# A change to a kernel

A Trainium2 kernel in Tile for eight cores. Each change is traced through the code before it is run; then its result is given, and at the end why.

## The inputs

From the reference program:

~~~python
D_MODEL = 1024
BATCH = 1
SEQ = 512
DEPTH = 2
HEAD_DIM = 64
N_HEADS = D_MODEL // HEAD_DIM
MOBA_HEADS = N_HEADS // 4
DIL_HEADS = N_HEADS - MOBA_HEADS
SB_HEAD_DIM = 128
SB_HEADS = D_MODEL // SB_HEAD_DIM
MOBA_BLOCK = 256
MOBA_TOPK = 3
DILATED_PAIRS = ((128, 1), (512, 4), (2048, 16))
Q_BLOCK = 128
SB_GROUP_BLOCKS = 8
SB_CUM = 64
FFN_DIM = ((8 * D_MODEL // 3 + 127) // 128) * 128
CONV_WIDTH = 3
ROPE_THETA = 10000.0
LN_EPS = 1e-5
N_EVEN = (DEPTH + 1) // 2
N_ODD = DEPTH // 2
DEEPNORM_ALPHA = (2 * DEPTH) ** 0.25
DEEPNORM_BETA = (8 * DEPTH) ** -0.25
kernel_name = "hybrid_moba_dilated_stickbreak_convffn"
_drawn_inputs = setup_float32
def setup_float32(seed: int = 0) -> dict:
    key = jax.random.key(0)
    ks = jax.random.split(key, 20)
    D, F = D_MODEL, FFN_DIM
    sd = D ** -0.5
    def qkv_weight(k0, n):
        a, b, c = jax.random.split(k0, 3)
        wq = jax.random.normal(a, (n, D, D), jnp.float32) * sd
        wk = jax.random.normal(b, (n, D, D), jnp.float32) * sd
        wv = jax.random.normal(c, (n, D, D), jnp.float32) * sd * DEEPNORM_BETA
        return jnp.concatenate([wq, wk, wv], axis=-1)
    return {
        "x": jax.random.normal(ks[0], (BATCH, SEQ, D), jnp.float32),
        "w_qkv_ab": qkv_weight(ks[1], N_EVEN),
        "w_o_ab": jax.random.normal(ks[2], (N_EVEN, D, D), jnp.float32) * sd * DEEPNORM_BETA,
        "w_qkv_c": qkv_weight(ks[3], N_ODD),
        "w_o_c": jax.random.normal(ks[4], (N_ODD, D, D), jnp.float32) * sd * DEEPNORM_BETA,
        "ln_mix_g": 1.0 + 0.02 * jax.random.normal(ks[5], (DEPTH, D), jnp.float32),
        "ln_mix_b": 0.02 * jax.random.normal(ks[6], (DEPTH, D), jnp.float32),
        "w_up": jax.random.normal(ks[7], (DEPTH, D, 2 * F), jnp.float32) * sd * DEEPNORM_BETA,
        "conv_w": jax.random.normal(ks[8], (DEPTH, CONV_WIDTH, 2 * F), jnp.float32) * CONV_WIDTH ** -0.5,
        "conv_b": 0.01 * jax.random.normal(ks[9], (DEPTH, 2 * F), jnp.float32),
        "w_down": jax.random.normal(ks[10], (DEPTH, F, D), jnp.float32) * F ** -0.5 * DEEPNORM_BETA,
        "ln_ffn_g": 1.0 + 0.02 * jax.random.normal(ks[11], (DEPTH, D), jnp.float32),
        "ln_ffn_b": 0.02 * jax.random.normal(ks[12], (DEPTH, D), jnp.float32),
    }
def setup_float32(seed=0):
    import zlib
    import numpy as np
    out = dict(_drawn_inputs(seed))
    spreads = {}
    factors = {'conv_b': 29.443}
    for name, (base, spread) in spreads.items():
        noise = np.random.default_rng([zlib.crc32(name.encode()), seed]).standard_normal(out[name].shape)
        drawn = base * np.exp(spread * noise) if base else spread * noise
        out[name] = __import__('jax').numpy.asarray(drawn.astype(out[name].dtype))
    for name, factor in factors.items():
        out[name] = (out[name] * factor).astype(out[name].dtype)
    return out
def setup_inputs():
    return {k: jnp.asarray(v).astype(jnp.bfloat16) for k, v in setup_float32(0).items()}
~~~

## The kernel

This version passes the check below.

~~~python
import numpy as np
import ml_dtypes
from concourse import mybir, bass
import concourse.tile as tile
BF = mybir.dt.bfloat16
F32 = mybir.dt.float32
ACT = mybir.ActivationFunctionType
ALU = mybir.AluOpType
AX = mybir.AxisListType
G8 = [list(range(8))]
S, D, F = 512, 1024, 2816
FS = F // 8
ALPHA = float((2 * 2) ** 0.25)
EPS = 1e-5
NEG = -1.0e30
def input_shard_spec():
    return {}
def _tables():
    bf = ml_dtypes.bfloat16
    ident = np.eye(128, dtype=np.float32)
    rot = np.zeros((128, 128), np.float32)
    for h in range(2):
        for d in range(32):
            rot[h * 64 + d + 32, h * 64 + d] = -1.0
            rot[h * 64 + d, h * 64 + d + 32] = 1.0
    jj = np.arange(128)
    tri = np.where(jj[:, None] >= jj[None, :], -1.0, 0.0)
    ones = np.full((128, 128), -1.0)
    strict = np.where(jj[:, None] < jj[None, :], 0.0, NEG)
    mean = np.full((128, 128), 1.0 / D)
    cst = np.stack([ident, rot, tri, ones, strict, mean], 1).astype(bf)
    diff = 384 + np.arange(128)[:, None] - np.arange(512)[None, :]
    causal = diff >= 0
    cnt = ((diff <= 128) & causal).astype(np.int32) + (causal & (diff % 4 == 0)) + (causal & (diff % 16 == 0))
    lg = np.where(cnt > 0, np.log(np.maximum(cnt, 1).astype(np.float64)), NEG)
    hi = lg.astype(np.float32).astype(bf)
    lo = np.where(cnt > 0, lg - hi.astype(np.float64), 0.0).astype(np.float32).astype(bf)
    dil = np.stack([hi, lo], 1)
    mob = np.stack([np.where(causal, 0.0, NEG).astype(bf), np.zeros((128, 512), bf)], 1)
    masks = np.stack([mob, mob] + [dil] * 6, 0)
    inv = 1.0 / (10000.0 ** (np.arange(0, 64, 2, dtype=np.float32) / 64.0))
    ang = np.arange(S, dtype=np.float32)[None, :] * inv.astype(np.float32)[:, None]
    c = np.tile(np.cos(ang), (4, 1)).astype(np.float32)
    s = np.tile(np.sin(ang), (4, 1)).astype(np.float32)
    rope = np.stack([c, s], 1)
    return cst, masks, rope
def kernel(tc, ins, outs):
    import contextlib
    nc = tc.nc
    cst_np, mask_np, rope_np = _tables()
    cst_d = nc.inline_tensor(cst_np, name="cst_tab")
    mask_d = nc.inline_tensor(mask_np, name="mask_tab")
    rope_d = nc.inline_tensor(rope_np, name="rope_tab")
    x_in = ins["x"]
    out = outs[0]
    NOSYNC = mybir.DependencyInfo(mybir.DependencyClass.NoSync, mybir.DependencyReason.DATA)
    SYNC = mybir.DependencyInfo(mybir.DependencyClass.Sync, mybir.DependencyReason.DATA)
    with contextlib.ExitStack() as es:
        cp = es.enter_context(tc.sbuf_pool(name="const", bufs=1))
        wp = es.enter_context(tc.sbuf_pool(name="weights", bufs=1))
        ap = es.enter_context(tc.sbuf_pool(name="acts", bufs=1))
        w2p = es.enter_context(tc.sbuf_pool(name="work", bufs=2))
        w3p = es.enter_context(tc.sbuf_pool(name="work3", bufs=3))
        psu = es.enter_context(tc.psum_pool(name="psu", bufs=5))
        pso = es.enter_context(tc.psum_pool(name="pso", bufs=2))
        pss = es.enter_context(tc.psum_pool(name="pss", bufs=1))
        def psum_u(name, shape=(128, 512), dt=F32):
            return psu.tile(list(shape), dt, name=name, tag="u")
        cst = cp.tile([128, 6, 128], BF, name="cst")
        xall = ap.tile([128, 2, 8 * 512], BF, name="xall", tag="xall")
        xn = xall[:, 0, :].rearrange("p (t d) -> p t d", t=4)
        xo = ap.tile([64, D], BF, name="xo")
        mask = cp.tile([128, 2, 512], BF, name="mask")
        rope = cp.tile([128, 2, 512], F32, name="rope")
        nc.sync.dma_start(out=cst[:], in_=cst_d[:, :, :])
        for t in range(4):
            nc.sync.dma_start(out=xn[:, t, :], in_=x_in[0, t * 128:(t + 1) * 128, :])
        pid = nc.sync.partition_id()
        wqkv, wo, wup, wdn = [None] * 2, [None] * 2, [None] * 2, [None] * 2
        def dma(after=None, **kw):
            d = nc.sync.dma_start(**kw)
            if after is not None:
                tc.add_manual_dep(d.ins, after.ins.name, SYNC, reason="load gate")
            return d
        def load_wqkv(l, after=None, rope_first=None):
            src = ins["w_qkv_ab"] if l == 0 else ins["w_qkv_c"]
            w = wp.tile([128, 8, 3, 128], BF, name=f"wqkv{l}")
            for j in range(3):
                dma(after, out=w[:, :, j, :],
                    in_=src[0, :, bass.ds(pid * 128 + j * D, 128)].rearrange("(c p) n -> p c n", p=128))
                if j == 0 and rope_first is not None:
                    rope_first()
            wqkv[l] = w
        def load_wo(l, after=None):
            src = ins["w_o_ab"] if l == 0 else ins["w_o_c"]
            w = wp.tile([128, 8, D], BF, name=f"wo{l}", tag=f"wo{l}")
            for h in range(4):
                dma(after, out=w[:, 2 * h:2 * h + 2, :],
                    in_=src[0, 256 * h:256 * h + 256, :].rearrange("(c p) n -> p c n", p=128))
            wo[l] = w
        def load_wup(l, after=(None, None)):
            w = wp.tile([128, 8, 2, FS], BF, name=f"wup{l}")
            for j in range(2):
                dma(after[j], out=w[:, :, j, :],
                    in_=ins["w_up"][l, :, bass.ds(pid * FS + j * F, FS)].rearrange("(c p) n -> p c n", p=128))
            wup[l] = w
        def load_wdn(l, after=None):
            w = wp.tile([128, 3, D], BF, name=f"wdn{l}")
            dma(after, out=w[:, 0:2, :], in_=ins["w_down"][l, bass.ds(pid * FS, 256), :].rearrange("(j p) d -> p j d", p=128))
            dma(after, out=w[0:96, 2, :], in_=ins["w_down"][l, bass.ds(pid * FS + 256, 96), :])
            wdn[l] = w
        load_wqkv(0, rope_first=lambda: dma(out=rope[:], in_=rope_d[:, :, :]))
        dma(out=mask[:], in_=mask_d[bass.ds(pid, 1), :, :, :].rearrange("o p a b -> (o p) a b"))
        for h in range(2):
            dma(out=xo[32 * h:32 * h + 32, :], in_=x_in[0, bass.ds(pid * 32 + 256 * h, 32), :])
        prow = cp.tile([8, D], BF, name="prow")
        for i, n in enumerate(["ln_mix_g", "ln_mix_b", "ln_ffn_g", "ln_ffn_b"]):
            dma(out=prow[2 * i:2 * i + 2, :], in_=ins[n][:, :])
        crow = cp.tile([16, FS], BF, name="crow")
        for j in range(2):
            dma(out=crow[6 * j:6 * j + 6, :],
                in_=ins["conv_w"][:, :, bass.ds(pid * FS + j * F, FS)].rearrange("l j f -> (l j) f"))
            dma(out=crow[12 + 2 * j:14 + 2 * j, :], in_=ins["conv_b"][:, bass.ds(pid * FS + j * F, FS)])
        load_wo(0)
        ident = cst[:, 0, :]
        rot = cst[:, 1, :]
        tri = cst[:, 2, :]
        mones = cst[:, 3, :]
        strict = cst[:, 4, :]
        mean_w = cst[:, 5, :]
        one_t = cp.tile([128, 1], F32, name="one_t")
        nc.vector.memset(one_t[:], 1.0)
        warm = cp.tile([128, 512], BF, name="warm")
        nc.vector.memset(warm[:], 0.0)
        vpad = ap.tile([128, 4, 4, 64], BF, name="vpad")
        nc.gpsimd.memset(vpad[:], 0.0)
        qpad = ap.tile([128, 2, 512], BF, name="qpad")
        nc.gpsimd.memset(qpad[:], 0.0)
        def warmup(n, name):
            ps = psum_u(f"warm_{name}")
            for _ in range(n):
                nc.tensor.matmul(ps[:], lhsT=warm[:, 0:128], rhs=warm[:], start=True, stop=True)
        tab = {"pre": None, "name": None, "used": []}
        def table(name):
            if tab["name"] == name:
                return
            pre = nc.scalar.preload_act_table_set(name)
            for u in tab["used"]:
                tc.add_manual_dep(pre.ins, u.name, NOSYNC, reason="act table")
            tab.update(pre=pre, name=name, used=[])
        def act(o, i, func, **kw):
            table("silu_and_others" if func == ACT.Silu else "natural_log_exp_and_others")
            a_ = nc.scalar.activation(o, i, func, **kw)
            tc.add_manual_dep(a_.ins, tab["pre"].ins.name, NOSYNC, reason="act table")
            tab["used"].append(a_.ins)
            return a_
        table("natural_log_exp_and_others")
        warmup(6, "w0")
        xT = xall[:, 1, :].rearrange("p (c t) -> p c t", c=8)
        for c in range(8):
            pt = psum_u(f"xt{c}", dt=BF)
            for t in range(4):
                nc.tensor.transpose(pt[:, t * 128:(t + 1) * 128], xn[:, t, c * 128:(c + 1) * 128], ident)
            if c % 2 == 0:
                nc.vector.tensor_copy(xT[:, c, :], pt[:])
            else:
                nc.scalar.copy(xT[:, c, :], pt[:])
        par = cp.tile([128, 8, 8], F32, name="par")
        cpm = cp.tile([128, 3, 16], F32, name="cpm")
        parb = cp.tile([128, 8, 8], BF, name="parb")
        gb = cp.tile([128, 8, 8, 32], BF, name="gb")
        ub = [[ap.tile([128, 514], BF, name=f"ub{c}{j}") for j in range(2)] for c in range(3)]
        for c in range(3):
            for j in range(2):
                nc.gpsimd.memset(ub[c][j][:, 0:2], 0.0)
        res0 = [ap.tile([128, 8, 32], F32, name=f"res0{h}") for h in range(2)]
        def setup_params():
            pt = psum_u("xo_t", dt=BF)
            for c in range(8):
                nc.tensor.transpose(pt[:, c * 64:(c + 1) * 64], xo[:, c * 128:(c + 1) * 128], cst[0:64, 0, 0:64])
            pv_ = pt[:].rearrange("p (c h t) -> p c h t", c=8, h=2)
            for h in range(2):
                nc.scalar.mul(res0[h][:], pv_[:, :, h, :], ALPHA)
            pp = psum_u("pp_t", dt=BF)
            for c in range(8):
                nc.tensor.transpose(pp[:, c * 8:(c + 1) * 8], prow[:, c * 128:(c + 1) * 128], cst[0:8, 0, 0:8])
            for c in range(3):
                n = 128 if c < 2 else 96
                nc.tensor.transpose(pp[0:n, 64 + c * 16:80 + c * 16], crow[:, c * 128:c * 128 + n], cst[0:16, 0, 0:16])
            nc.vector.tensor_copy(par[:].rearrange("p a b -> p (a b)"), pp[:, 0:64])
            nc.vector.tensor_copy(cpm[:, 0:2, :].rearrange("p a b -> p (a b)"), pp[:, 64:96])
            nc.vector.tensor_copy(cpm[0:96, 2, :], pp[0:96, 96:112])
            nc.vector.tensor_copy(parb[:], par[:])
            for i in range(8):
                nc.gpsimd.tensor_copy(gb[:, i, :, :], par[:, :, i:i + 1].broadcast_to([128, 8, 32]))
        dgt = {}
        def conv_diags(l):
            c, n = 2, 96
            for j in range(2):
                for i in range(3):
                    d = cp.tile([128, 128], BF, name=f"dt{l}{j}{i}")
                    nc.vector.tensor_scalar(d[0:n, 0:n], ident[0:n, 0:n], cpm[0:n, c, 6 * j + 3 * l + i:6 * j + 3 * l + i + 1],
                                            None, op0=ALU.mult)
                    dgt[l, c, j, i] = d
        wrows = {}
        def weight_rows(name, w, gi, tiles):
            width = tiles[-1][1] + tiles[-1][2]
            t = cp.tile([2, width], BF, name=f"wr_{name}")
            ps = psum_u(f"wc_{name}")
            for i, (sl, _, n) in enumerate(tiles):
                for k in range(8):
                    nc.tensor.matmul(ps[0:n, 2 * i:2 * i + 2], lhsT=w[(slice(None), k) + sl], rhs=parb[:, k, gi:gi + 3:2],
                                     start=(k == 0), stop=(k == 7))
            cols = w2p.tile([128, 16], BF, name=f"wcs_{name}", tag="wcs")
            nt = len(tiles)
            if tiles[-1][2] == 128:
                nc.vector.tensor_copy(cols[:, 0:2 * nt], ps[:, 0:2 * nt])
            else:
                for i, (_, _, n) in enumerate(tiles):
                    nc.vector.tensor_copy(cols[0:n, 2 * i:2 * i + 2], ps[0:n, 2 * i:2 * i + 2])
            pr = psum_u(f"wt_{name}", (128, 1024), BF)
            for i, (_, c0, n) in enumerate(tiles):
                nc.tensor.transpose(pr[0:2, c0:c0 + n], cols[0:n, 2 * i:2 * i + 2], ident[0:n, 0:n])
            nc.scalar.copy(t[:], pr[0:2, 0:width])
            wrows[name] = t
        UPT = [((j, slice(c * 128, min(c * 128 + 128, FS))), j * FS + c * 128, 128 if c < 2 else 96)
               for j in range(2) for c in range(3)]
        QKT = [((j,), j * 128, 128) for j in range(3)]
        def a2a(dst, src, st):
            with tc.collective(replica_groups=G8, shared_outs=[dst], sems=1, stream=st) as cc:
                (r,) = cc.sems
                inc = cc.remote_dma_broadcast_einops(dst, src, remote_sem=r, rearrange="R p S f -> S p R f")
                cc.wait_inc(r, inc, acquire=[dst])
                return cc.last_trigger
        def allgather(dst, src, st):
            with tc.collective(replica_groups=G8, shared_outs=[dst], sems=1, stream=st) as cc:
                (r,) = cc.sems
                inc = cc.remote_dma_broadcast_einops(dst, src, remote_sem=r, repeat="R p f -> S p R f")
                cc.wait_inc(r, inc, acquire=[dst])
                return cc.last_trigger
        STR = ["sa", "sb"]
        def stats(tag, yb):
            sq = w2p.tile([128, 256], BF, name=f"sq_{tag}", tag="ln_sq")
            nc.scalar.activation(sq[:], yb[:], ACT.Square)
            st = pss.tile([128, 64], F32, name=f"st_{tag}", tag="s")
            for c in range(8):
                nc.tensor.matmul(st[:, 0:32], lhsT=mean_w, rhs=yb[:, c * 32:(c + 1) * 32], start=(c == 0), stop=(c == 7))
            for c in range(8):
                nc.tensor.matmul(st[:, 32:64], lhsT=mean_w, rhs=sq[:, c * 32:(c + 1) * 32], start=(c == 0), stop=(c == 7))
            nm = w2p.tile([128, 32], F32, name=f"nm_{tag}", tag="ln_nm")
            v = w2p.tile([128, 32], F32, name=f"v_{tag}", tag="ln_v")
            nc.vector.tensor_scalar(nm[:], st[:, 0:32], -1.0, None, op0=ALU.mult)
            nc.vector.tensor_tensor(v[:], nm[:], nm[:], op=ALU.mult)
            nc.vector.tensor_tensor(v[:], st[:, 32:64], v[:], op=ALU.subtract)
            nc.vector.tensor_scalar(v[:], v[:], 0.0, EPS, op0=ALU.max, op1=ALU.add)
            act(v[:], v[:], ACT.Ln)
            return nm, v
        def norm_send(tag, h, m_ps, rx, gi, bi):
            yb = w2p.tile([128, 256], BF, name=f"yb_{tag}", tag="ln_yb")
            yg = w2p.tile([128, 256], BF, name=f"yg_{tag}", tag="ln_yg")
            xg = w2p.tile([128, 8, 8, 32], BF, name=f"xg_{tag}", tag="xg")
            sg = w2p.tile([128, 8, 48], F32, name=f"sg_{tag}", tag="lsg")
            msg = w2p.tile([128, 48], F32, name=f"msg_{tag}", tag="msg")
            rxf = rx[:].rearrange("p a b -> p (a b)")
            nc.vector.tensor_tensor(yb[:], rxf, m_ps[:, 0:256], op=ALU.add)
            nc.vector.tensor_tensor(yg[:], yb[:], gb[:, gi, :, :].rearrange("p a b -> p (a b)"), op=ALU.mult)
            with tc.collective(replica_groups=G8, shared_outs=[xg[:], sg[:]], sems=2, stream=STR[h]) as cc:
                r1, r2 = cc.sems
                xgf = xg[:].rearrange("p r c t -> p r (c t)")
                inc = cc.remote_dma_broadcast_einops(xgf, yg[:], remote_sem=r1, repeat="R p f -> S p R f")
                cc.wait_inc(r1, inc, acquire=[xg[:]])
                nm, v = stats(tag, yb)
                rstd = msg[:, 0:32]
                act(rstd, v[:], ACT.Exp, scale=-0.5)
                act(msg[:, 32:48].bitcast(BF), v[:], ACT.Exp, scale=0.5)
                nc.vector.tensor_copy(msg[0:1, 32:48].bitcast(BF), nm[0:1, :])
                inc = cc.remote_dma_broadcast_einops(sg[:], msg[:], remote_sem=r2, repeat="R p f -> S p R f")
                trig = cc.last_trigger
                cc.wait_inc(r2, inc, acquire=[sg[:]])
            yf = w2p.tile([128, 8, 32], F32, name=f"yf_{tag}", tag="ln_yf")
            nc.vector.tensor_tensor(yf[:].rearrange("p a b -> p (a b)"), rxf, m_ps[:, 0:256], op=ALU.add)
            rn = w2p.tile([128, 8, 32], F32, name=f"rn_{tag}", tag=f"ln_rn{h}")
            def residual():
                bc = [128, 8, 32]
                nc.gpsimd.tensor_tensor(yf[:], yf[:], nm[:].unsqueeze(1).broadcast_to(bc), op=ALU.add)
                nc.gpsimd.tensor_tensor(yf[:], yf[:], rstd.unsqueeze(1).broadcast_to(bc), op=ALU.mult)
                nc.gpsimd.tensor_tensor(yf[:], yf[:], gb[:, gi, :, :], op=ALU.mult)
                nc.gpsimd.tensor_tensor(yf[:], yf[:], gb[:, bi, :, :], op=ALU.add)
                nc.gpsimd.tensor_scalar(rn[:], yf[:], ALPHA, None, op0=ALU.mult)
            return rn, (xg, sg), trig, residual
        def final_norm(tag, h, m_ps, rx, gi, bi):
            yb = w2p.tile([128, 256], BF, name=f"yb_{tag}", tag="ln_yb")
            yf = w2p.tile([128, 8, 32], F32, name=f"yf_{tag}", tag="ln_yf")
            rxf = rx[:].rearrange("p a b -> p (a b)")
            nc.vector.tensor_tensor(yb[:], rxf, m_ps[:, 0:256], op=ALU.add)
            nc.vector.tensor_tensor(yf[:].rearrange("p a b -> p (a b)"), rxf, m_ps[:, 0:256], op=ALU.add)
            nm, v = stats(tag, yb)
            bc = [128, 8, 32]
            rstd = w2p.tile([128, 32], F32, name=f"rs_{tag}", tag="ln_rs")
            act(rstd[:], v[:], ACT.Exp, scale=-0.5)
            nc.vector.tensor_tensor(yf[:], yf[:], nm[:].unsqueeze(1).broadcast_to(bc), op=ALU.add)
            nc.vector.tensor_tensor(yf[:], yf[:], gb[:, gi, :, :], op=ALU.mult)
            nc.vector.tensor_tensor(yf[:], yf[:], rstd[:].unsqueeze(1).broadcast_to(bc), op=ALU.mult)
            xb = w2p.tile([128, 8, 32], BF, name=f"xb_{tag}", tag="ln_xb")
            nc.vector.tensor_tensor(xb[:], yf[:], gb[:, bi, :, :], op=ALU.add)
            return xb
        def rstd_of(sg, n=128):
            return sg[0:n, :, 0:32]
        def out_proj(l, h, o_ps, res):
            oT = w2p.tile([128, 256], BF, name=f"oT{l}{h}", tag="oT")
            nc.vector.tensor_copy(oT[:, 0:128], o_ps[:, 0:128])
            nc.scalar.copy(oT[:, 128:256], o_ps[:, 128:256])
            oA = w2p.tile([128, 8, 32], BF, name=f"oA{l}{h}", tag="oA")
            trig = a2a(oA[:], oT[:].rearrange("p (s f) -> p s f", s=8), STR[h])
            m_ps = pso.tile([128, 512], F32, name=f"m{l}{h}", tag="o")
            for c in range(8):
                for r in range(8):
                    nc.tensor.matmul(m_ps[:, c * 32:(c + 1) * 32], lhsT=wo[l][:, r, c * 128:(c + 1) * 128], rhs=oA[:, r, :],
                                     start=(r == 0), stop=(r == 7))
            return m_ps, trig
        def ffn_up(l, h, xs):
            xg, sg = xs
            hT = w2p.tile([128, 3, 256], BF, name=f"hT{l}{h}", tag="hT")
            for c in range(3):
                n = 128 if c < 2 else 96
                pss_ = []
                for j in range(2):
                    ps = psum_u(f"up{l}{h}_{c}_{j}")
                    for k in range(8):
                        nc.tensor.matmul(ps[0:n, 0:256], lhsT=wup[l][:, k, j, c * 128:c * 128 + n], rhs=xg[:, :, k, :],
                                         start=(k == 0), stop=False)
                    pss_.append(ps)
                cvs = []
                for j in range(2):
                    ps = pss_[j]
                    nc.tensor.matmul(ps[0:n, 0:256], lhsT=wrows[f"up{l}"][:, j * FS + c * 128:j * FS + c * 128 + n],
                                     rhs=sg[0:2, :, 32:48].bitcast(BF), start=False, stop=True)
                    u = ub[c][j]
                    nc.vector.tensor_tensor(u[0:n, 2 + 256 * h:258 + 256 * h].rearrange("p (r t) -> p r t", r=8),
                                            ps[0:n, 0:256].rearrange("p (r t) -> p r t", r=8), rstd_of(sg, n), op=ALU.mult)
                    w0, w1, w2 = (cpm[0:n, c, 6 * j + 3 * l + i:6 * j + 3 * l + i + 1] for i in range(3))
                    us = [u[0:n, 256 * h + i:256 * h + i + 256] for i in range(3)]
                    if c == 2:
                        for i in range(3):
                            nc.tensor.matmul(ps[0:n, 256:512], lhsT=dgt[l, c, j, i][0:n, 0:n], rhs=us[i],
                                             start=(i == 0), stop=(i == 2))
                        cvs.append(ps[0:n, 256:512])
                    else:
                        t = w3p.tile([128, 256], F32, name=f"ct{l}{h}{c}{j}", tag="ct")
                        nc.scalar.mul(t[0:n, :], us[2], w2)
                        nc.vector.scalar_tensor_tensor(t[0:n, :], us[1], w1, t[0:n, :], op0=ALU.mult, op1=ALU.add)
                        nc.vector.scalar_tensor_tensor(t[0:n, :], us[0], w0, t[0:n, :], op0=ALU.mult, op1=ALU.add)
                        cvs.append(t[0:n, :])
                cg, cv = cvs
                g = w3p.tile([128, 256], F32, name=f"sg{l}{h}_{c}", tag="sg")
                act(g[0:n, :], cg, ACT.Silu, bias=cpm[0:n, c, 12 + l:13 + l])
                nc.vector.scalar_tensor_tensor(hT[0:n, c, :], cv, cpm[0:n, c, 14 + l:15 + l], g[0:n, :], op0=ALU.add, op1=ALU.mult)
            return hT
        def ffn_down(l, h, hT):
            sb = w2p.tile([128, 8, 8, 32], BF, name=f"sb{l}{h}", tag="sb")
            rb = w2p.tile([128, 8, 8, 32], BF, name=f"rb{l}{h}", tag="rb")
            for c2 in range(4):
                ps = psum_u(f"dn{l}{h}_{c2}")
                for ci in range(2):
                    c = 2 * c2 + ci
                    for j in range(3):
                        n = 128 if j < 2 else 96
                        nc.tensor.matmul(ps[:, ci * 256:(ci + 1) * 256], lhsT=wdn[l][0:n, j, c * 128:(c + 1) * 128],
                                         rhs=hT[0:n, j, :], start=(j == 0), stop=(j == 2))
                src = ps[:].rearrange("p (c s t) -> p s c t", c=2, s=8)
                if c2 % 2 == 0:
                    nc.scalar.copy(sb[:, :, 2 * c2:2 * c2 + 2, :], src)
                else:
                    nc.vector.tensor_copy(sb[:, :, 2 * c2:2 * c2 + 2, :], src)
            trig = a2a(rb[:].rearrange("p r c t -> p r (c t)"), sb[:].rearrange("p s c t -> p s (c t)"), STR[h])
            return rb, trig
        def ffn_reduce(l, h, rb):
            m_ps = pso.tile([128, 512], F32, name=f"f{l}{h}", tag="o")
            for r in range(8):
                nc.tensor.matmul(m_ps[:, 0:256], lhsT=ident, rhs=rb[:, r, :, :].rearrange("p c t -> p (c t)"),
                                 start=(r == 0), stop=(r == 7))
            return m_ps
        def proj0(j):
            ps = psum_u(f"qk{j}")
            for k in range(8):
                nc.tensor.matmul(ps[:], lhsT=wqkv[0][:, k, j, :], rhs=xT[:, k, :], start=(k == 0), stop=(k == 7))
            c1 = w2p.tile([128, 512], BF, name=f"rc{j}", tag="spt")
            s1 = w2p.tile([128, 512], BF, name=f"rs{j}", tag="a")
            nc.vector.tensor_tensor(c1[:], ps[:], rope[:, 0, :], op=ALU.mult)
            nc.vector.tensor_tensor(s1[:], ps[:], rope[:, 1, :], op=ALU.mult)
            return c1, s1
        def rope_mm(j, cs):
            p2 = psum_u(f"rp{j}")
            nc.tensor.matmul(p2[:], lhsT=ident, rhs=cs[0][:], start=True, stop=False)
            nc.tensor.matmul(p2[:], lhsT=rot, rhs=cs[1][:], start=False, stop=True)
            return p2
        kT = ap.tile([128, 512], BF, name="kT")
        cs0 = proj0(0)
        cs1 = proj0(1)
        p2 = rope_mm(0, cs0)
        nc.scalar.mul(qpad[0:64, 0, :], p2[0:64, :], 0.125)
        nc.scalar.mul(qpad[64:128, 1, :], p2[64:128, :], 0.125)
        pv = psum_u("v0")
        for t in range(4):
            for k in range(8):
                nc.tensor.matmul(pv[:, t * 128:(t + 1) * 128], lhsT=xT[:, k, t * 128:(t + 1) * 128], rhs=wqkv[0][:, k, 2, :],
                                 start=(k == 0), stop=(k == 7))
        p2 = rope_mm(1, cs1)
        nc.scalar.copy(kT[:], p2[:])
        nc.vector.tensor_copy(vpad[:, :, 0:4:3, :], pv[:].rearrange("p (t h d) -> p t h d", t=4, h=2))
        nmx = cp.tile([128, 8], F32, name="nmx")
        sm = cp.tile([128, 8], F32, name="sm")
        rs = cp.tile([128, 8], F32, name="rsm")
        def attn0(hf):
            o_ps = pso.tile([128, 512], F32, name=f"oT0_{hf}", tag="o")
            qts = (0, 1) if hf == 0 else (2, 3)
            Ps, dgs = {}, {}
            for h in range(2):
                for qt in qts:
                    W = (qt + 1) * 128
                    s_ps = psum_u(f"s{h}{qt}")
                    c0 = (3 - qt) * 128
                    nc.tensor.matmul(s_ps[:, 0:W], lhsT=ident, rhs=mask[:, 0, c0:512], start=True, stop=False)
                    nc.tensor.matmul(s_ps[:, 0:W], lhsT=ident, rhs=mask[:, 1, c0:512], start=False, stop=False)
                    nc.tensor.matmul(s_ps[:, 0:W], lhsT=qpad[:, h, qt * 128:(qt + 1) * 128], rhs=kT[:, 0:W],
                                     start=False, stop=True)
                    i = h * 4 + qt
                    nc.vector.tensor_reduce(nmx[:, i:i + 1], s_ps[:, 0:W], axis=AX.X, op=ALU.max, negate=True)
                    P = ap.tile([128, 512], BF, name=f"P{h}{qt}", tag=f"P{h}{qt}")
                    act(P[:, 0:W], s_ps[:, 0:W], ACT.Exp, bias=nmx[:, i:i + 1], accum_out=sm[:, i:i + 1])
                    nc.vector.reciprocal(rs[:, i:i + 1], sm[:, i:i + 1])
                    dg = ap.tile([128, 128], BF, name=f"dg{h}{qt}")
                    nc.vector.tensor_scalar(dg[:], ident, rs[:, i:i + 1], None, op0=ALU.mult)
                    Ps[h, qt], dgs[h, qt] = P, dg
            nk = qts[1] + 1
            for h in range(2):
                for kb in range(nk):
                    pt2 = psum_u(f"pt{hf}{h}{kb}")
                    lo = max(kb, qts[0])
                    o0 = (lo - qts[0]) * 128
                    for qt in range(lo, qts[1] + 1):
                        nc.tensor.matmul(pt2[:, (qt - qts[0]) * 128:(qt - qts[0] + 1) * 128],
                                         lhsT=Ps[h, qt][:, kb * 128:(kb + 1) * 128], rhs=dgs[h, qt][:], start=True, stop=True)
                    PT = w3p.tile([128, 256], BF, name=f"PT{hf}{h}{kb}", tag="cc")
                    if kb % 2 == 0:
                        nc.scalar.copy(PT[:, o0:256], pt2[:, o0:256])
                    else:
                        nc.vector.tensor_copy(PT[:, o0:256], pt2[:, o0:256])
                    nc.tensor.matmul(o_ps[:, o0:256], lhsT=vpad[:, kb, 2 * h:2 * h + 2, :].rearrange("p a b -> p (a b)"),
                                     rhs=PT[:, o0:256], start=(h == 0 and kb == 0), stop=(h == 1 and kb == nk - 1),
                                     skip_group_check=True)
            return o_ps
        o_a = attn0(0)
        setup_params()
        o_b = attn0(1)
        m_a, trig_a = out_proj(0, 0, o_a, res0[0])
        load_wup(0, after=(trig_a, trig_a))
        ra, xga, _, res_a = norm_send("m00", 0, m_a, res0[0], 0, 2)
        m_b, trig_b = out_proj(0, 1, o_b, res0[1])
        load_wdn(0, after=trig_b)
        rb_, xgb, trig, res_b = norm_send("m01", 1, m_b, res0[1], 0, 2)
        weight_rows("up0", wup[0], 0, UPT)
        conv_diags(0)
        load_wqkv(1, after=trig)
        load_wo(1, after=trig)
        res_a()
        res_b()
        hTa = ffn_up(0, 0, xga)
        hTb = ffn_up(0, 1, xgb)
        pa, _ = ffn_down(0, 0, hTa)
        pb, _ = ffn_down(0, 1, hTb)
        m_a = ffn_reduce(0, 0, pa)
        ra, ga, _, res_a = norm_send("f00", 0, m_a, ra, 4, 6)
        weight_rows("qkv", wqkv[1], 4, QKT)
        m_b = ffn_reduce(0, 1, pb)
        rb_, gb_, trig, res_b = norm_send("f01", 1, m_b, rb_, 4, 6)
        load_wup(1, after=(trig, trig))
        load_wdn(1, after=trig)
        res_a()
        res_b()
        conv_diags(1)
        qT1 = ap.tile([128, 512], BF, name="qT1", tag="P00")
        kT1 = ap.tile([128, 512], BF, name="kT1", tag="P10")
        v1 = ap.tile([128, 4, 128], BF, name="v1", tag="P01")
        vT1 = ap.tile([128, 512], BF, name="vT1", tag="P11")
        def qkv1(h, xs):
            xg, sg = xs
            cs = slice(256 * h, 256 * h + 256)
            for j in range(3):
                ps = psum_u(f"qkv1_{h}{j}")
                for k in range(8):
                    nc.tensor.matmul(ps[:, 0:256], lhsT=wqkv[1][:, k, j, :], rhs=xg[:, :, k, :], start=(k == 0), stop=False)
                nc.tensor.matmul(ps[:, 0:256], lhsT=wrows["qkv"][:, j * 128:(j + 1) * 128], rhs=sg[0:2, :, 32:48].bitcast(BF),
                                 start=False, stop=True)
                dst = (qT1, kT1, vT1)[j][:, cs].rearrange("p (r t) -> p r t", r=8)
                src = ps[:, 0:256].rearrange("p (r t) -> p r t", r=8)
                if j == 0:
                    nc.vector.scalar_tensor_tensor(dst, src, float(128 ** -0.5), rstd_of(sg), op0=ALU.mult, op1=ALU.mult)
                else:
                    nc.vector.tensor_tensor(dst, src, rstd_of(sg), op=ALU.mult)
            pv1 = psum_u(f"v1p{h}", dt=BF)
            for t in range(2):
                nc.tensor.transpose(pv1[:, t * 128:(t + 1) * 128], vT1[:, (2 * h + t) * 128:(2 * h + t + 1) * 128], ident)
            nc.vector.tensor_copy(v1[:, 2 * h:2 * h + 2, :].rearrange("p a b -> p (a b)"), pv1[:, 0:256])
        def attn1(hf):
            Q0 = 256 * hf
            groups = [[1, 0]] if hf == 0 else [[3, 2], [1, 0]]
            o_ps = pso.tile([128, 512], F32, name=f"oT1_{hf}", tag="o")
            zs, spans = [], {}
            for gi, g in enumerate(groups):
                z = psum_u(f"z{hf}{gi}")
                off = 0
                for n_, kb in enumerate(g):
                    q0 = max(Q0, kb * 128)
                    wd = Q0 + 256 - q0
                    spans[kb] = (gi, off, q0, wd)
                    diag = kb * 128 >= Q0
                    if diag:
                        nc.tensor.matmul(z[:, off:off + 128], lhsT=ident, rhs=strict, start=(n_ == 0), stop=False,
                                         skip_group_check=True)
                    nc.tensor.matmul(z[:, off:off + wd], lhsT=kT1[:, kb * 128:kb * 128 + 128], rhs=qT1[:, q0:q0 + wd],
                                     start=(n_ == 0 and not diag), stop=True, skip_group_check=True)
                    off += wd
                zs.append((z, off))
            sps = []
            first = True
            for gi, g in enumerate(groups):
                z, Wt = zs[gi]
                mn = w2p.tile([128, 512], F32, name=f"mn{hf}{gi}", tag="mn")
                nc.vector.tensor_scalar(mn[:, 0:Wt], z[:, 0:Wt], 40.0, None, op0=ALU.min)
                act(mn[:, 0:Wt], mn[:, 0:Wt], ACT.Exp)
                act(mn[:, 0:Wt], mn[:, 0:Wt], ACT.Ln, bias=one_t[:])
                spt = w2p.tile([128, 512], BF, name=f"sp{hf}{gi}", tag="spt")
                nc.vector.tensor_tensor(spt[:, 0:Wt], mn[:, 0:Wt], z[:, 0:Wt], op=ALU.max)
                sps.append(spt)
                for kb in g:
                    _, off, q0, wd = spans[kb]
                    for k2 in range(kb + 1, (2 if hf == 0 else 4)):
                        gi2, off2, q2, wd2 = spans[k2]
                        nc.tensor.matmul(z[:, off + q2 - q0:off + wd], lhsT=mones, rhs=sps[gi2][:, off2:off2 + wd2],
                                         start=False, stop=False, skip_group_check=True)
                    nc.tensor.matmul(z[:, off:off + wd], lhsT=tri, rhs=spt[:, off:off + wd], start=False, stop=True,
                                     skip_group_check=True)
                a = w2p.tile([128, 512], BF, name=f"a{hf}{gi}", tag="a")
                act(a[:, 0:Wt], z[:, 0:Wt], ACT.Exp)
                for kb in g:
                    _, off, q0, wd = spans[kb]
                    nc.tensor.matmul(o_ps[:, q0 - Q0:256], lhsT=v1[:, kb, :], rhs=a[:, off:off + wd],
                                     start=first, stop=(kb == 0), skip_group_check=True)
                    first = False
            return o_ps
        qkv1(0, ga)
        o_a = attn1(0)
        qkv1(1, gb_)
        o_b = attn1(1)
        m_a, _ = out_proj(1, 0, o_a, ra)
        ra, xga, _, res_a = norm_send("m10", 0, m_a, ra, 1, 3)
        weight_rows("up1", wup[1], 1, UPT)
        m_b, _ = out_proj(1, 1, o_b, rb_)
        rb_, xgb, _, res_b = norm_send("m11", 1, m_b, rb_, 1, 3)
        res_a()
        res_b()
        hTa = ffn_up(1, 0, xga)
        hTb = ffn_up(1, 1, xgb)
        def finish(h, x4b):
            po = psum_u(f"out{h}", (128, 1024), BF)
            for c in range(8):
                nc.tensor.transpose(po[0:32, c * 128:(c + 1) * 128], x4b[:, c, :], ident)
            on = w2p.tile([32, D], BF, name=f"on{h}", tag="on")
            nc.vector.tensor_copy(on[:, 0:512], po[0:32, 0:512])
            nc.scalar.copy(on[:, 512:1024], po[0:32, 512:1024])
            og = (wp if h == 0 else ap).tile([32, 8, D], BF, name=f"og{h}", tag="wo0" if h == 0 else "xall")
            allgather(og[:], on[:], STR[h])
            nc.sync.dma_start(out=out[0, 256 * h:256 * h + 256, :].rearrange("(r t) d -> t r d", t=32), in_=og[:])
        pa, _ = ffn_down(1, 0, hTa)
        pb, _ = ffn_down(1, 1, hTb)
        m_a = ffn_reduce(1, 0, pa)
        finish(0, final_norm("f10", 0, m_a, ra, 5, 7))
        m_b = ffn_reduce(1, 1, pb)
        finish(1, final_norm("f11", 1, m_b, rb_, 5, 7))
~~~

## The check

Each version is built for the chip and then run in the instruction-level simulator with its race detector on. The run must end, and the outputs must be finite and agree with the reference within bounds. A version can fail by a data race, a semaphore race, a deadlock, NaN or inf, wrong values, a read of memory that it has not written, or a refusal by the build. The simulator fills memory that was never written with NaN and refuses most reads of bytes that still belong to an earlier tile. Tile gives a tile its slot at its first write; tiles of one tag take their slots in the order in which the code first writes them, while other ready work may be reordered; a deadlock over slots is found when the kernel is built.

## Change 1, to the kernel above

~~~diff
--- before.py
+++ after.py
@@ -82,14 +82,12 @@
             if after is not None:
                 tc.add_manual_dep(d.ins, after.ins.name, SYNC, reason="load gate")
             return d
-        def load_wqkv(l, after=None, rope_first=None):
+        def load_wqkv(l, after=None):
             src = ins["w_qkv_ab"] if l == 0 else ins["w_qkv_c"]
             w = wp.tile([128, 8, 3, 128], BF, name=f"wqkv{l}")
             for j in range(3):
                 dma(after, out=w[:, :, j, :],
                     in_=src[0, :, bass.ds(pid * 128 + j * D, 128)].rearrange("(c p) n -> p c n", p=128))
-                if j == 0 and rope_first is not None:
-                    rope_first()
             wqkv[l] = w
         def load_wo(l, after=None):
             src = ins["w_o_ab"] if l == 0 else ins["w_o_c"]
@@ -109,7 +107,8 @@
             dma(after, out=w[:, 0:2, :], in_=ins["w_down"][l, bass.ds(pid * FS, 256), :].rearrange("(j p) d -> p j d", p=128))
             dma(after, out=w[0:96, 2, :], in_=ins["w_down"][l, bass.ds(pid * FS + 256, 96), :])
             wdn[l] = w
-        load_wqkv(0, rope_first=lambda: dma(out=rope[:], in_=rope_d[:, :, :]))
+        load_wqkv(0)
+        dma(out=rope[:], in_=rope_d[:, :, :])
         dma(out=mask[:], in_=mask_d[bass.ds(pid, 1), :, :, :].rearrange("o p a b -> (o p) a b"))
         for h in range(2):
             dma(out=xo[32 * h:32 * h + 32, :], in_=x_in[0, bass.ds(pid * 32 + 256 * h, 32), :])
@@ -129,6 +128,8 @@
         strict = cst[:, 4, :]
         mean_w = cst[:, 5, :]
         one_t = cp.tile([128, 1], F32, name="one_t")
+        lna_t = cp.tile([128, 1], F32, name="lna_t")
+        nc.vector.memset(lna_t[:], float(np.log(ALPHA)))
         nc.vector.memset(one_t[:], 1.0)
         warm = cp.tile([128, 512], BF, name="warm")
         nc.vector.memset(warm[:], 0.0)
@@ -140,21 +141,11 @@
             ps = psum_u(f"warm_{name}")
             for _ in range(n):
                 nc.tensor.matmul(ps[:], lhsT=warm[:, 0:128], rhs=warm[:], start=True, stop=True)
-        tab = {"pre": None, "name": None, "used": []}
-        def table(name):
-            if tab["name"] == name:
-                return
-            pre = nc.scalar.preload_act_table_set(name)
-            for u in tab["used"]:
-                tc.add_manual_dep(pre.ins, u.name, NOSYNC, reason="act table")
-            tab.update(pre=pre, name=name, used=[])
+        pre = nc.scalar.preload_act_table_set("natural_log_exp_and_others")
         def act(o, i, func, **kw):
-            table("silu_and_others" if func == ACT.Silu else "natural_log_exp_and_others")
             a_ = nc.scalar.activation(o, i, func, **kw)
-            tc.add_manual_dep(a_.ins, tab["pre"].ins.name, NOSYNC, reason="act table")
-            tab["used"].append(a_.ins)
+            tc.add_manual_dep(a_.ins, pre.ins.name, NOSYNC, reason="act table")
             return a_
-        table("natural_log_exp_and_others")
         warmup(6, "w0")
         xT = xall[:, 1, :].rearrange("p (c t) -> p c t", c=8)
         for c in range(8):
@@ -169,6 +160,7 @@
         cpm = cp.tile([128, 3, 16], F32, name="cpm")
         parb = cp.tile([128, 8, 8], BF, name="parb")
         gb = cp.tile([128, 8, 8, 32], BF, name="gb")
+        ab = {i: cp.tile([128, 8, 32], F32, name=f"ab{i}") for i in (2, 3, 6)}
         ub = [[ap.tile([128, 514], BF, name=f"ub{c}{j}") for j in range(2)] for c in range(3)]
         for c in range(3):
             for j in range(2):
@@ -193,6 +185,8 @@
             nc.vector.tensor_copy(parb[:], par[:])
             for i in range(8):
                 nc.gpsimd.tensor_copy(gb[:, i, :, :], par[:, :, i:i + 1].broadcast_to([128, 8, 32]))
+        def alpha_rows(i):
+            nc.gpsimd.tensor_scalar(ab[i][:], par[:, :, i:i + 1].broadcast_to([128, 8, 32]), ALPHA, None, op0=ALU.mult)
         dgt = {}
         def conv_diags(l):
             c, n = 2, 96
@@ -273,6 +267,8 @@
                 rstd = msg[:, 0:32]
                 act(rstd, v[:], ACT.Exp, scale=-0.5)
                 act(msg[:, 32:48].bitcast(BF), v[:], ACT.Exp, scale=0.5)
+                ars = w2p.tile([128, 32], F32, name=f"ars_{tag}", tag="ln_ars")
+                act(ars[:], v[:], ACT.Exp, scale=-0.5, bias=lna_t[:])
                 nc.vector.tensor_copy(msg[0:1, 32:48].bitcast(BF), nm[0:1, :])
                 inc = cc.remote_dma_broadcast_einops(sg[:], msg[:], remote_sem=r2, repeat="R p f -> S p R f")
                 trig = cc.last_trigger
@@ -280,14 +276,13 @@
             yf = w2p.tile([128, 8, 32], F32, name=f"yf_{tag}", tag="ln_yf")
             nc.vector.tensor_tensor(yf[:].rearrange("p a b -> p (a b)"), rxf, m_ps[:, 0:256], op=ALU.add)
             rn = w2p.tile([128, 8, 32], F32, name=f"rn_{tag}", tag=f"ln_rn{h}")
-            def residual():
+            with tc.issue_after(trig.ins):
                 bc = [128, 8, 32]
                 nc.gpsimd.tensor_tensor(yf[:], yf[:], nm[:].unsqueeze(1).broadcast_to(bc), op=ALU.add)
-                nc.gpsimd.tensor_tensor(yf[:], yf[:], rstd.unsqueeze(1).broadcast_to(bc), op=ALU.mult)
+                nc.gpsimd.tensor_tensor(yf[:], yf[:], ars[:].unsqueeze(1).broadcast_to(bc), op=ALU.mult)
                 nc.gpsimd.tensor_tensor(yf[:], yf[:], gb[:, gi, :, :], op=ALU.mult)
-                nc.gpsimd.tensor_tensor(yf[:], yf[:], gb[:, bi, :, :], op=ALU.add)
-                nc.gpsimd.tensor_scalar(rn[:], yf[:], ALPHA, None, op0=ALU.mult)
-            return rn, (xg, sg), trig, residual
+                nc.gpsimd.tensor_tensor(rn[:], yf[:], ab[bi][:], op=ALU.add)
+            return rn, (xg, sg), trig
         def final_norm(tag, h, m_ps, rx, gi, bi):
             yb = w2p.tile([128, 256], BF, name=f"yb_{tag}", tag="ln_yb")
             yf = w2p.tile([128, 8, 32], F32, name=f"yf_{tag}", tag="ln_yf")
@@ -347,14 +342,26 @@
                         cvs.append(ps[0:n, 256:512])
                     else:
                         t = w3p.tile([128, 256], F32, name=f"ct{l}{h}{c}{j}", tag="ct")
-                        nc.scalar.mul(t[0:n, :], us[2], w2)
+                        nc.scalar.activation(t[0:n, :], us[2], ACT.Identity, scale=w2,
+                                             bias=cpm[0:n, c, 12 + 2 * j + l:13 + 2 * j + l])
                         nc.vector.scalar_tensor_tensor(t[0:n, :], us[1], w1, t[0:n, :], op0=ALU.mult, op1=ALU.add)
                         nc.vector.scalar_tensor_tensor(t[0:n, :], us[0], w0, t[0:n, :], op0=ALU.mult, op1=ALU.add)
                         cvs.append(t[0:n, :])
                 cg, cv = cvs
                 g = w3p.tile([128, 256], F32, name=f"sg{l}{h}_{c}", tag="sg")
-                act(g[0:n, :], cg, ACT.Silu, bias=cpm[0:n, c, 12 + l:13 + l])
-                nc.vector.scalar_tensor_tensor(hT[0:n, c, :], cv, cpm[0:n, c, 14 + l:15 + l], g[0:n, :], op0=ALU.add, op1=ALU.mult)
+                e = w3p.tile([128, 256], F32, name=f"se{l}{h}_{c}", tag="se")
+                if c == 2:
+                    nc.vector.tensor_scalar(g[0:n, :], cg, cpm[0:n, c, 12 + l:13 + l], -40.0, op0=ALU.add, op1=ALU.max)
+                else:
+                    nc.vector.tensor_scalar(g[0:n, :], cg, -40.0, None, op0=ALU.max)
+                act(e[0:n, :], g[0:n, :], ACT.Exp, scale=-1.0)
+                if c == 2:
+                    nc.vector.scalar_tensor_tensor(g[0:n, :], cv, cpm[0:n, c, 14 + l:15 + l], g[0:n, :], op0=ALU.add, op1=ALU.mult)
+                else:
+                    nc.vector.tensor_tensor(g[0:n, :], cv, g[0:n, :], op=ALU.mult)
+                act(e[0:n, :], e[0:n, :], ACT.Ln, bias=one_t[0:n, :])
+                act(e[0:n, :], e[0:n, :], ACT.Exp, scale=-1.0)
+                nc.vector.tensor_tensor(hT[0:n, c, :], g[0:n, :], e[0:n, :], op=ALU.mult)
             return hT
         def ffn_down(l, h, hT):
             sb = w2p.tile([128, 8, 8, 32], BF, name=f"sb{l}{h}", tag="sb")
@@ -432,6 +439,9 @@
                     dg = ap.tile([128, 128], BF, name=f"dg{h}{qt}")
                     nc.vector.tensor_scalar(dg[:], ident, rs[:, i:i + 1], None, op0=ALU.mult)
                     Ps[h, qt], dgs[h, qt] = P, dg
+            return o_ps, qts, Ps, dgs
+        def attn0_pv(hf, st_):
+            o_ps, qts, Ps, dgs = st_
             nk = qts[1] + 1
             for h in range(2):
                 for kb in range(nk):
@@ -450,35 +460,29 @@
                                      rhs=PT[:, o0:256], start=(h == 0 and kb == 0), stop=(h == 1 and kb == nk - 1),
                                      skip_group_check=True)
             return o_ps
-        o_a = attn0(0)
+        o_a = attn0_pv(0, attn0(0))
         setup_params()
-        o_b = attn0(1)
+        alpha_rows(2)
+        st_b = attn0(1)
         m_a, trig_a = out_proj(0, 0, o_a, res0[0])
         load_wup(0, after=(trig_a, trig_a))
-        ra, xga, _, res_a = norm_send("m00", 0, m_a, res0[0], 0, 2)
+        load_wdn(0, after=trig_a)
+        ra, xga, _ = norm_send("m00", 0, m_a, res0[0], 0, 2)
+        o_b = attn0_pv(1, st_b)
         m_b, trig_b = out_proj(0, 1, o_b, res0[1])
-        load_wdn(0, after=trig_b)
-        rb_, xgb, trig, res_b = norm_send("m01", 1, m_b, res0[1], 0, 2)
+        rb_, xgb, trig = norm_send("m01", 1, m_b, res0[1], 0, 2)
         weight_rows("up0", wup[0], 0, UPT)
         conv_diags(0)
         load_wqkv(1, after=trig)
         load_wo(1, after=trig)
-        res_a()
-        res_b()
         hTa = ffn_up(0, 0, xga)
+        pa, _ = ffn_down(0, 0, hTa)
+        alpha_rows(6)
+        m_a = ffn_reduce(0, 0, pa)
+        ra, ga, _ = norm_send("f00", 0, m_a, ra, 4, 6)
         hTb = ffn_up(0, 1, xgb)
-        pa, _ = ffn_down(0, 0, hTa)
         pb, _ = ffn_down(0, 1, hTb)
-        m_a = ffn_reduce(0, 0, pa)
-        ra, ga, _, res_a = norm_send("f00", 0, m_a, ra, 4, 6)
         weight_rows("qkv", wqkv[1], 4, QKT)
-        m_b = ffn_reduce(0, 1, pb)
-        rb_, gb_, trig, res_b = norm_send("f01", 1, m_b, rb_, 4, 6)
-        load_wup(1, after=(trig, trig))
-        load_wdn(1, after=trig)
-        res_a()
-        res_b()
-        conv_diags(1)
         qT1 = ap.tile([128, 512], BF, name="qT1", tag="P00")
         kT1 = ap.tile([128, 512], BF, name="kT1", tag="P10")
         v1 = ap.tile([128, 4, 128], BF, name="v1", tag="P01")
@@ -551,30 +555,35 @@
             return o_ps
         qkv1(0, ga)
         o_a = attn1(0)
+        m_b = ffn_reduce(0, 1, pb)
+        rb_, gb_, trig = norm_send("f01", 1, m_b, rb_, 4, 6)
+        load_wup(1, after=(trig, trig))
+        load_wdn(1, after=trig)
+        conv_diags(1)
+        alpha_rows(3)
+        m_a, _ = out_proj(1, 0, o_a, ra)
+        ra, xga, _ = norm_send("m10", 0, m_a, ra, 1, 3)
         qkv1(1, gb_)
         o_b = attn1(1)
-        m_a, _ = out_proj(1, 0, o_a, ra)
-        ra, xga, _, res_a = norm_send("m10", 0, m_a, ra, 1, 3)
         weight_rows("up1", wup[1], 1, UPT)
+        hTa = ffn_up(1, 0, xga)
+        pa, _ = ffn_down(1, 0, hTa)
         m_b, _ = out_proj(1, 1, o_b, rb_)
-        rb_, xgb, _, res_b = norm_send("m11", 1, m_b, rb_, 1, 3)
-        res_a()
-        res_b()
-        hTa = ffn_up(1, 0, xga)
+        rb_, xgb, _ = norm_send("m11", 1, m_b, rb_, 1, 3)
+        m_a = ffn_reduce(1, 0, pa)
+        xfa = final_norm("f10", 0, m_a, ra, 5, 7)
         hTb = ffn_up(1, 1, xgb)
+        pb, _ = ffn_down(1, 1, hTb)
         def finish(h, x4b):
             po = psum_u(f"out{h}", (128, 1024), BF)
             for c in range(8):
                 nc.tensor.transpose(po[0:32, c * 128:(c + 1) * 128], x4b[:, c, :], ident)
-            on = w2p.tile([32, D], BF, name=f"on{h}", tag="on")
+            on = w2p.tile([32, D], BF, name=f"on{h}", tag="mn")
             nc.vector.tensor_copy(on[:, 0:512], po[0:32, 0:512])
             nc.scalar.copy(on[:, 512:1024], po[0:32, 512:1024])
             og = (wp if h == 0 else ap).tile([32, 8, D], BF, name=f"og{h}", tag="wo0" if h == 0 else "xall")
             allgather(og[:], on[:], STR[h])
             nc.sync.dma_start(out=out[0, 256 * h:256 * h + 256, :].rearrange("(r t) d -> t r d", t=32), in_=og[:])
-        pa, _ = ffn_down(1, 0, hTa)
-        pb, _ = ffn_down(1, 1, hTb)
-        m_a = ffn_reduce(1, 0, pa)
-        finish(0, final_norm("f10", 0, m_a, ra, 5, 7))
+        finish(0, xfa)
         m_b = ffn_reduce(1, 1, pb)
         finish(1, final_norm("f11", 1, m_b, rb_, 5, 7))
~~~

### Trace

1. Hunks in order.
 - `load_wqkv` loses `rope_first`; the `rope` load follows the three weight loads.
 - `lna_t` [128,1] F32 holds ln(ALPHA).
 - The table switcher becomes one `pre` load; `act` keeps one NOSYNC edge to it.
 - `ab` adds three [128,8,32] F32 tiles; `alpha_rows(i)` fills one on gpsimd.
 - `norm_send` gains `ars` (tag `ln_ars`), runs the residual inline under `tc.issue_after(trig.ins)`, and returns three values.
 - `ffn_up` moves the conv bias into an Identity activation and builds silu from Exp and Ln with `e` (tag `se`, 3 slots).
 - `attn0` splits into scores and `attn0_pv`.
 - The main sequence interleaves the two halves; `wdn[0]` is gated on `trig_a`.
 - `on` moves to tag `mn`.

2. Rope load. `rope` is first read in `proj0`, after the DMA in code, so Tile orders that read after the load. Only the issue order changes. Closed.

3. Activation table. Does any function need a set other than `natural_log_exp_and_others`? Silu is gone: its only call was in `ffn_up`. Exp and Ln are both in that set according to the Trainium skill's ScalarE page, which also says cheap functions such as copy and identity are filler in every set. Square already ran in `stats` without a table edge of its own. One load suffices.

4. Alpha algebra. Old: `rn = ALPHA*((yf+nm)*rstd*g + b)`. New: `ars = exp(-0.5*v + ln ALPHA)`, which is ALPHA*rstd, and `rn = (yf+nm)*ars*g + ab[bi]` with `ab = ALPHA*par`. The `bi` values passed to `norm_send` are 2 (m00, m01), 6 (f00, f01) and 3 (m10, m11), exactly the keys (2, 3, 6). `alpha_rows(2)` precedes m00, `alpha_rows(6)` precedes f00 and `alpha_rows(3)` precedes m10. `par` is written in `setup_params`, before all three. `final_norm` uses `gb[:, 7]` and no `ab`. The `lna_t` memset precedes its first reader. Values agree.

5. GpSimd residual. Does an instruction read partitions written by another Q7 core? Every operand is elementwise on 128 partitions with broadcasts only in free dimensions, so core k touches only its own 16. No operand is PSUM: `yf` is filled by VectorE. `trig` is `cc.last_trigger`, already used through `.ins` in the load gates. The NoSync edges point back to an earlier instruction, and none of the sends before it needs `rn`, so no cycle appears.

6. Silu. With x = conv + bias: `g = max(x,-40)`, `e = exp(-g)`, at most e^40 ≈ 2.4e17, finite in fp32. Then `g = cv*g`, `e = ln(e+1)`, `e = exp(-e)` = sigmoid, and `hT = g*e`. Is `g` overwritten before Exp has read it? The in-place write is a later access to the same tile, so Tile orders it after the ScalarE read. For large x, e tends to 0, ln 1 = 0 and sigmoid = 1. At the clamp the result is about -40*4e-18, negligible. No inf arises.

7. Bias indices. For c<2 the bias is `12 + 2*j + l`: j=0 gives 12+l and j=1 gives 14+l, the old columns. For c=2 the PSUM path adds 12+l in `tensor_scalar` and 14+l in `scalar_tensor_tensor`, once each. In the c=2 product only `cv` is a PSUM tensor and `g` is SBUF, so the limit of one PSUM tensor input holds. SBUF inputs all start at partition 0, as does `one_t[0:n, :]`.

8. Conv halo. Half 1 reads `ub` columns 256 to 513, of which 256 and 257 come from half 0. `ffn_up(0,0)` writes 2..257 and `ffn_up(0,1)` writes 258..513 and reads the halo; only then does `ffn_up(1,0)` rewrite 2..257. Code order keeps this: 00, 01, 10, 11. Good.

9. PSUM tag `o`, two slots. `attn0(1)` calls `pso.tile` early; does that disturb the order? The slot is taken at first write, in `attn0_pv`. Code order is itself a valid schedule.

10. PSUM tag `u`, five slots. Does the attn0 split hold score banks? Each `s_ps` ends with its Exp; only SBUF `P` and `dg` carry over, under distinct names per (h, qt). `ffn_up` holds two at a time and `attn1` at most two z tiles. `pss` has one user, `stats`, whose reads end inside it. No hold.

11. Two-slot SBUF tags. `xg`/`sg`: m00, m01, f00, f01, m10, m11. f00 reuses m00's, last read in `ffn_up(0,0)`, earlier; f01 reuses m01's, read in `ffn_up(0,1)`, earlier; m10 needs `qkv1(0, ga)` and m11 needs `qkv1(1, gb_)`, both earlier. `rb` and `sb`: (1,0) reuses (0,0), reduced long before; (1,1) reuses (0,1), reduced before f01. `ln_rn0`: m10 reuses m00's, last read by f00. `ln_xb` holds `xfa` in one slot until `finish(0)`, and f11 takes the other. `mn`: mn00, mn10, mn11, on0, on1, each freed in turn; both shapes are 2048 bytes. No slot cycle.

12. Names. `ra` passes m00, f00, m10, f10; `rb_` passes m01, f01, m11, f11. `gb_` is set by f01 before `qkv1(1, gb_)`. `xgb` for `ffn_up(0,1)` is m01's and for `ffn_up(1,1)` m11's. `wup[1]`, `wdn[1]`, `conv_diags(1)` and `weight_rows("up1")` all precede `ffn_up(1,0)`. `attn1(0)` reads only tokens 0..255, written by `qkv1(0)`.

13. Collectives. Stream `sa` carries a2a, m00, down, f00, a2a, m10, down, gather; `sb` carries the same sequence for half 1. All cores run one program, so per-stream order is identical everywhere and waits stay with their increments.

14. SBUF space, per partition with 32-byte rounding.
 - const: 1536+2048+4096+2048+704+32+32+1024+256+192+128+4096+3072 (ab)+3072 (dt)+3584 (wr)+96 = 26016.
 - weights: 12288+32768+22528+12288 = 79872.
 - acts: 16384+2048+2048+2048+6336+2048+1024+8192+2048 = 42176.
 - work: 26336 per slot, twice = 52672.
 - work3: 3584*3 = 10752.
 The total is 211488 against about 208 KiB, so about 1,300 bytes remain. The old `on` tag would have added 4096 and overflowed; its move to `mn` makes the fit. Unseen builder constants could use some of the margin, but nothing printed does.

15. Weighing. No fault is found. The riskiest new accesses are the pulled-forward `norm_send` calls reusing `xg`/`sg`, closed by `hTa = ffn_up(0, 0, xga)` standing before f00 and `qkv1(0, ga)` before m10. The remaining doubt is the narrow SBUF margin. A pass is forecast.

Verdict before the run: it passes the check (chance of passing: 87 in 100).

### Result

The version passed the check.

## Why change 1 passed

A near version read memory that it had not written, or went out of bounds:

~~~text
concourse.bass_interp.WorkerFailure: Worker process crashed during simulation: 1 (exit code 1), 2 (exit code 1), 3 (exit code 1), 4 (exit code 1), 5 (exit code 1), 6 (exit code 1), 7 (exit code 1), 8 (exit code 1)
Worker 1 raised RuntimeError: Attempt to read data for sbuf tensor ab2_223 (id: 24) accessed memory that's uninitialized
(The other workers' errors are in this exception's `raised`, and on stderr.)
~~~

From that version to this one:

~~~diff
--- before.py
+++ after.py
@@ -463,4 +463,5 @@
         o_a = attn0_pv(0, attn0(0))
         setup_params()
+        alpha_rows(2)
         st_b = attn0(1)
         m_a, trig_a = out_proj(0, 0, o_a, res0[0])
@@ -470,5 +471,4 @@
         o_b = attn0_pv(1, st_b)
         m_b, trig_b = out_proj(0, 1, o_b, res0[1])
-        alpha_rows(2)
         rb_, xgb, trig = norm_send("m01", 1, m_b, res0[1], 0, 2)
         weight_rows("up0", wup[0], 0, UPT)
~~~

The place that the near version broke is the new buffer `ab[2]`. The residual in `norm_send` now runs inline and ends with `nc.gpsimd.tensor_tensor(rn[:], yf[:], ab[bi][:], op=ALU.add)`, so `ab[bi]` is read when `norm_send` is called. The first call with `bi` 2 is m00.

Tile derives dependencies from the order in which the code traces accesses: a read traced before any write gets no edge to a later write. In this version `alpha_rows(2)` stands directly after `setup_params()`, which fills `par`, and before `norm_send("m00", ...)`, so the add waits for the fill.

In the near version `alpha_rows(2)` stood after `out_proj(0, 1, ...)` and before m01's `norm_send`. m00's add was therefore traced first, over a tile nobody had written, and the message names that tile: "sbuf tensor ab2_223" accessed memory that is uninitialized. The message does not print the reading instruction; m00's add is the only read of `ab[2]` traced before the fill, and m01's add, the only other read, is traced after it and waits for it.

The same rule covers the other two rows: `alpha_rows(6)` precedes f00 and `alpha_rows(3)` precedes m10. The rule comes from the code's order and Tile's dependency tracking; the message confirms it. No chip run is shown.

The trace in hindsight. The forecast was right. Step 4 decided it: it paired each `alpha_rows(i)` with the first `norm_send` using that `bi`, and put `alpha_rows(2)` ahead of m00, the very order the near version broke. Step 15 ranked the `xg`/`sg` reuse as riskiest instead. Step 11's slot chains for that reuse hold: m10 follows `qkv1(0, ga)` and m11 follows `qkv1(1, gb_)` in the code. 

The result settles step 14's doubt: the build found space with the printed tiles. Step 3 rested Identity on the ScalarE page's filler remark, which names it, and Square on its earlier use in `stats`; it had no full list of the set.

To carry over. When a deferred block is made inline and reads a new precomputed tile, check that the call filling each index stands, in code order, before the first call that reads that index.
